# A change to a kernel

A Trainium2 kernel in raw Bass. Each change is traced through the code before it is run; then its result is given, and at the end why.

## The inputs

From the reference program:

~~~python
D_MODEL = 1024
BATCH = 1
SEQ = 1024
DEPTH = 1
CHUNK = 64
POOL_WIDTH = 1024
POOL_WINDOWS = (2, 4, 8, 16)
POOL_GROUPS = len(POOL_WINDOWS)
POOL_GROUP_WIDTH = POOL_WIDTH // POOL_GROUPS
HGRN_WIDTH = 1024
HGRN_EXPAND = 128
HGRN_HEADS = HGRN_WIDTH // HGRN_EXPAND
HGRN_HEAD_V = HGRN_WIDTH // HGRN_HEADS
MIX_WIDTH = POOL_WIDTH + HGRN_WIDTH
IN_WIDTH = 2 * POOL_WIDTH + 4 * HGRN_WIDTH
EPS = 1e-6
MIX_WIDTH_2 = D_MODEL
HEAD_DIM = 64
ATTN_WIDTH = MIX_WIDTH_2 // 2
ATTN_HEADS = ATTN_WIDTH // HEAD_DIM
SGU_WIDTH = MIX_WIDTH_2 - ATTN_WIDTH
SGU_GROUP_DIM = 64
SGU_GROUPS = SGU_WIDTH // SGU_GROUP_DIM
SGU_CHUNK = 128
DILATED_PATTERNS = ((128, 1), (512, 4), (2048, 16))
BLOCK_Q = 128
ROPE_THETA = 500000.0
ROT_DIM = HEAD_DIM // 4
ROT_HALF = ROT_DIM // 2
D_FF = ((8 * D_MODEL // 3 + 255) // 256) * 256
IN_PROJ_WIDTH = 3 * ATTN_WIDTH + 2 * SGU_WIDTH
RMS_EPS = 1e-6
LN_EPS = 1e-5
_drawn_inputs = setup_inputs
def setup_inputs(seed=0):
    out = dict(first_inputs(seed))
    for name, value in second_inputs(seed + 1).items():
        if name != "x":
            out[name + "_2"] = value
    return out
def setup_inputs(seed=0):
    import zlib
    import numpy as np
    out = dict(_drawn_inputs(seed))
    spreads = {}
    factors = {'ada_b': 3.178,
     'pool_scale': 12.975,
     'hgrn_norm_w': 10.055,
     'sgu_ln_gain_2': 6.401,
     'sgu_ln_bias_2': 35.819}
    for name, (base, spread) in spreads.items():
        noise = np.random.default_rng([zlib.crc32(name.encode()), seed]).standard_normal(out[name].shape)
        drawn = base * np.exp(spread * noise) if base else spread * noise
        out[name] = __import__('jax').numpy.asarray(drawn.astype(out[name].dtype))
    for name, factor in factors.items():
        out[name] = (out[name] * factor).astype(out[name].dtype)
    return out
~~~

## The kernel

This version passes the check below. Parts that the changes do not touch are left out, as marked.

~~~python
import math
from contextlib import ExitStack
import numpy as np
import concourse.bass as bass
import concourse.mybir as mybir
F32 = mybir.dt.float32
F32R = mybir.dt.float32r
I32 = mybir.dt.int32
ACT = mybir.ActivationFunctionType
ALU = mybir.AluOpType
AX = mybir.AxisListType
P = 128
D = 1024
S = 1024
KT = D // P
NT = S // P
HALF = 512
PAGE = 1024
HEADS = 8
SPANS = [64, 32, 16, 8, 4, 2, 1]
NL = len(SPANS)
# ... lines 22 to 24 left out
DH = 64
AH = 8
ATT = 512
ROT = 8
SGU_G = 8
D_FF = 2816
FT = D_FF // P
EPS = 1e-6
LN_EPS = 1e-5
# ... lines 34 to 37 left out
ROPE_STEPS = 17
NEG = -1e30
# ... lines 40 to 46 left out
U_HGRN = 0
U_POOL = U_HGRN + 4 * HEADS
U_OUT = U_POOL + 4 * GROUPS
U_IN2 = U_OUT + 16
U_OUT2 = U_IN2 + 20
U_GU = U_OUT2 + 8
# ... lines 53 to 60 stand in the diff
        def sb(name, shape, dt=F32):
            return ctx.enter_context(nc.sbuf_tensor(name, shape, dt))
        def sem(name):
            return ctx.enter_context(nc.semaphore(name))
        h_hi = sb("h_hi", [P, KT, S], F32R)
        h_lo = sb("h_lo", [P, KT, S], F32R)
        w_raw = sb("w_raw", [P, RAW, 1024])
        w_hi = sb("w_hi", [P, 2, 1024], F32R)
        w_lo = sb("w_lo", [P, 2, 1024], F32R)
        arena = sb("arena", [P, 27 * PAGE])
        ident = sb("ident", [P, P])
        ones = sb("ones", [P, P])
        cols = sb("cols", [P, VROWS])
        lvl_mask = sb("lvl_mask", [P, NL, 64], I32)
        st = sb("st", [P, 160])
        psum = ctx.enter_context(nc.psum_tensor("psum", [P, 8, HALF], F32))
        def page(i, n=1):
            return arena[:, i * PAGE:(i + n) * PAGE]
        def tiles(i, n=NT):
            return page(i, n).rearrange("p (t c) -> p t c", c=PAGE)
        def two_banks(slot):
            return psum[:, 2 * slot:2 * slot + 2, :].rearrange("p b n -> p (b n)")
        def col(name, i=0, n=1):
            return cols[:, VROW[name] + i:VROW[name] + i + n]
# ... lines 85 to 90 left out
        ss = st[:, 56:72]
        ms = st[:, 72:80]
        rstd = st[:, 80:88]
        end_decay = st[:, 88:96]
        mean = st[:, 96:104]
        neg_max = st[:, 104:112]
        r_den = st[:, 112:120]
        pos = st[:, 120:128]
        sums = st[:, 128:136]
        den_ = page(24)[:, 0:AH * NT]
        X0 = 0
        ADA = 8
        ACC = 17
        JUNK0 = 20
        ADAB = 21
        GATE_ROW = 26
# ... lines 107 to 113 stand in the diff
        RC = 20
        IDM = ident
# ... lines 116 to 119 left out
        vs_b, u_b, v_b, q_b, k_b = [page(4 * i, 4).rearrange("p (t c) -> p t c", c=ATT) for i in range(5)]
        SPAT, SPAT_T = 20, 21
        ROPE = page(22)
        ROPE_T = [page(23)[:, 0:512], page(23)[:, 512:1024], page(26)[:, 0:512]]
        JUNK3 = page(26)[:, 512:1024]
# ... lines 125 to 131 stand in the diff
        actp = [page(i) for i in range(FT)]
        y_half0 = page(22, 4).rearrange("p (t c) -> p t c", c=HALF)
        y_half1 = page(8, 4).rearrange("p (t c) -> p t c", c=HALF)
        x_mid = [nc.dram_tensor(f"x_mid{i}", [NT, P, D], F32, kind="Internal").ap() for i in range(2)]
        raw_in = [sem(f"raw_in{i}") for i in range(RAW)]
        w_rounded, w_ready, w_used = sem("w_rounded"), sem("w_ready"), sem("w_used")
# ... lines 138 to 146 left out
        sig_done, gsig_done, g_done, vt_done, q_done = (sem("sig_done"), sem("gsig_done"), sem("g_done"),
                                                        sem("vt_done"), sem("q_done"))
        f_done, k_done, fc_done, lf_done, b_done = (sem("f_done"), sem("k_done"), sem("fc_done"),
                                                    sem("lf_done"), sem("b_done"))
        eb_done, end_done, dk_done, ek_done, kdec_done, qe_done = (
            sem("eb_done"), sem("end_done"), sem("dk_done"), sem("ek_done"), sem("kdec_done"), sem("qe_done"))
        d_done, e_done, kl_done, lvl_done, task_full = (sem("d_done"), sem("e_done"), sem("kl_done"),
                                                        sem("lvl_done"), sem("task_full"))
        v_done, kd_done, diag_done, pick_done, s_done = (sem("v_done"), sem("kd_done"), sem("diag_done"),
                                                         sem("pick_done"), sem("s_done"))
        sq_done, ln_done, rs_done, o1_done, o_done = (sem("sq_done"), sem("ln_done"), sem("rs_done"),
                                                      sem("o1_done"), sem("o_done"))
# ... lines 159 to 164 left out
        in2_free, in2_full, lnrow_in, spat_in, bias_in, freq_in = (
            sem("in2_free"), sem("in2_full"), sem("lnrow_in"), sem("spat_in"), sem("bias_in"), sem("freq_in"))
        gelu_done, mean_done, var_done, lnorm = sem("gelu_done"), sem("mean_done"), sem("var_done"), sem("lnorm")
        tril_done, spat_full, spat_tr, sgu_full, sgu_done = (sem("tril_done"), sem("spat_full"), sem("spat_tr"),
                                                             sem("sgu_full"), sem("sgu_done"))
        rope_step, trig_done, rope_done = sem("rope_step"), sem("trig_done"), sem("rope_done")
        s_full, s_moved, max_done, p_done, pt_full, pt_done, pv_full, den_done, ao_done = (
            sem("s_full"), sem("s_moved"), sem("max_done"), sem("p_done"), sem("pt_full"), sem("pt_done"),
            sem("pv_full"), sem("den_done"), sem("ao_done"))
        gate_silu, act_done, out_sent, mixn_done = sem("gate_silu"), sem("act_done"), sem("out_sent"), sem("mixn_done")
        ln2_done = sem("ln2_done")
# ... lines 176 to 255 left out
        def _(pool):
# ... lines 257 to 273 left out
            for s in range(UNITS % 4):
# ... lines 275 to 292 stand in the diff
                wh = w_hi[:, c, kk * HALF:(kk + 1) * HALF]
                wl = w_lo[:, c, kk * HALF:(kk + 1) * HALF]
                pe.matmul(psum[:, t, :], xh, wh, start=start, stop=False)
# ... lines 296 to 327 left out
            V, KD, ATTN, SST = page(B_V), page(B_KD), page(B_ATT), page(B_S)
            def z_unit(u, j, out):
                pe.wait_ge(w_ready, u + 1)
# ... lines 331 to 413 stand in the diff
                pe.wait_ge(pw_in, 32)
                pw = page(PW[g // 2])[:, (g % 2) * HALF:(g % 2 + 1) * HALF].rearrange("p (c d) -> p c d", c=2)
                for dt in range(2):
                    if g:
                        pe.wait_ge(pmix_done, 2 * g + dt - 1)
                    else:
                        pe.wait_ge(o1_done if dt == 0 else ln_done, HEADS)
                    for half in range(2):
                        for c in range(2):
                            mm = pe.matmul(psum[:, 4 + 2 * dt + half, :], pw[:, c, dt * P:(dt + 1) * P],
# ... lines 424 to 438 stand in the diff
                pool_mix(g - 1)
            pool_mix(GROUPS - 1)
            def ring_unit(u, j, s0, start, last, e, n):
                pe.wait_ge(w_ready, u + 1)
                c, slot = u_par(u, j), j_par(j)
# ... lines 444 to 478 left out
            def tm_block(u, first, on_last, free):
                for j in range(4):
                    pe.wait_ge(w_ready, u + (j + 1))
                    for kk in range(2):
                        k = 2 * j + kk
                        for t in range(NT):
                            if k == 0 and free is not None:
                                free(t)
                            mm = tm_rows(j % 2, kk, k, t, k == 0, k == KT - 1)
# ... lines 488 to 491 left out
            with pe.Fori(1, 5) as b:
                tm_block(4 * b + U_IN2, False, in2_full, lambda t: pe.wait_ge(in2_free, 8 * b + (t - 7)))
            pe.wait_ge(in2_free, 40)
            pe.wait_ge(tril_done, 1)
# ... lines 496 to 513 stand in the diff
                    pe.wait_ge(s_moved, n - 1)
                po = DH * (h % 2)
                for c0 in range(0, (i + 1) * P, HALF):
                    c1 = min(c0 + HALF, (i + 1) * P)
                    o = two_banks(n % 2)[:, c0:c1]
                    qh, ql = [x[po:po + DH, h // 2, i * P:(i + 1) * P] for x in (h_hi, h_lo)]
                    kh, kl = [x[po:po + DH, 4 + h // 2, c0:c1] for x in (h_hi, h_lo)]
# ... lines 521 to 524 left out
            def p_t(n):
# ... lines 526 to 528 left out
                for j in range(n // AH + 1):
                    mm = pe.transpose(blocks128(two_banks(2), j), blocks128(probs[n % 4], j), ident[:])
                mm.then_inc(pt_full, 1)
# ... lines 532 to 542 stand in the diff
                if n < N:
                    qk(n)
                if 0 <= n - 2 < N:
# ... lines 546 to 551 stand in the diff
            pe.wait_ge(lo_done, 32)
# ... lines 553 to 573 left out
        def _(act):
# ... lines 575 to 588 left out
            def root(m):
                act.wait_ge(ms_done, m + 1)
                A(ms, ms, ACT.Sqrt).then_inc(sqrt_done, 1)
# ... lines 592 to 600 left out
            for t in range(NT):
# ... lines 602 to 604 left out
                A(page(JUNK0), tiles(X0)[:, t, :], ACT.Square, accum_out=ss[:, t:t + 1]).then_inc(ss_done, 1)
            root(0)
            act.wait_ge(mod_done, 2)
            take_hi(0, lambda k: mul_a[:, k:k + 1], lambda k: mod[:, k:k + 1])
# ... lines 609 to 615 stand in the diff
                    act.wait_ge(fc_done, it)
                A(page(B_SIG), two_banks(0), ACT.Sigmoid).then_inc(sig_done, 1)
                act.wait_ge(w_used, z0 + 2)
# ... lines 619 to 630 left out
            def take_v(it, z0):
                act.wait_ge(w_used, z0 + 3)
                copy(vt, two_banks(0)).then_inc(vt_done, 1)
            def back_a(h):
                act.wait_ge(b_done, h + 1)
# ... lines 636 to 644 stand in the diff
            def back_b(h):
# ... lines 646 to 655 stand in the diff
                return arena[:, bass.ds((MIX + 8 + it) * PAGE, PAGE)]
            front(0, 0)
            A(mix_slot(0), two_banks(1), ACT.Sigmoid).then_inc(gsig_done, 1)
# ... lines 659 to 728 left out
            act.dma_start(LN_ROWS[:, 0:512], ap["sgu_ln_gain_2"][0].partition_broadcast(P)).then_inc(lnrow_in, 16)
            act.dma_start(LN_ROWS[:, 512:1024], ap["sgu_ln_bias_2"][0].partition_broadcast(P)).then_inc(lnrow_in, 16)
# ... lines 731 to 767 stand in the diff
                    w = (n // AH + 1) * P
                    act.wait_ge(max_done, n + 1)
                    A(probs[n % 4][:, 0:w], probs[n % 4][:, 0:w], ACT.Exp, bias=neg_max[:, n % 8:n % 8 + 1],
# ... lines 771 to 778 stand in the diff
            root(4)
            root(5)
# ... lines 781 to 804 left out
        def _(dve):
            TT, TS, STT = dve.tensor_tensor, dve.tensor_scalar, dve.scalar_tensor_tensor
            def stats(m, src, width, eps):
                TS(ms, src, 1.0 / width, eps, ALU.mult, ALU.add).then_inc(ms_done, 1)
                dve.wait_ge(sqrt_done, m + 1)
                dve.reciprocal(rstd, ms).then_inc(rstd_done, 1)
                dve.wait_ge(rstd_done, m + 1)
# ... lines 812 to 862 left out
            TT(gate_row, two_banks(0), page(NPOST), ALU.mult).then_inc(mod_done, 1)
            take_lo(0, lambda k: mul_a[:, k:k + 1], lambda k: mod[:, k:k + 1])
            sig, kk_, bb, qq, qe = page(B_SIG), page(B_K), page(B_B), page(B_Q), page(B_QE)
            b_chunks = bb.rearrange("p (c t) -> p c t", t=P)
            def gate_g(it):
# ... lines 868 to 877 stand in the diff
                dve.wait_ge(lf_done, it + 1)
                for c in range(NT):
                    x = dve.tensor_tensor_scan(b_chunks[:, c, :], ones[:], b_chunks[:, c, :], 0.0, ALU.mult, ALU.add)
                x.then_inc(b_done, 1)
                dve.wait_ge(b_done, it + 1)
                kdt = page(B_KDT)
                TT(kdt.rearrange("p (c t) -> p c t", t=P), b_chunks[:, :, P - 1:P].to_broadcast([P, NT, P]), b_chunks, ALU.subtract).then_inc(dk_done, 1)
                dve.wait_ge(ek_done, it + 1)
                TT(kdt, kdt, kk_, ALU.mult).then_inc(kdec_done, 1)
            def halves(x, w):
# ... lines 888 to 984 stand in the diff
                m = mixp[2 * g + j]
                TT(m, m, two_banks(1), ALU.mult).then_inc(pg_done, 1)
# ... lines 987 to 1008 left out
            def pool_out(g):
                for dt in range(2):
                    dve.wait_ge(pm_full, 2 * g + dt + 1)
                    dve.wait_ge(pg_done, 2 * g + dt + 1)
# ... lines 1013 to 1022 stand in the diff
                pool_gate(g, 0)
                pool_gate(g, 1)
# ... lines 1025 to 1094 left out
            def wrapped(x):
# ... lines 1096 to 1098 left out
                rstep(TT(x, x, wrap, ALU.add))
                rstep(TS(x, x, PI_IN, -PI_IN, ALU.min, ALU.max))
            wrapped(ang)
# ... lines 1102 to 1120 stand in the diff
                        dve.wait_ge(in2_full, 7 * b + t + 1)
                    else:
                        dve.wait_ge(w_used, U_IN2 + 4 * b + 4)
                    if scale is None:
# ... lines 1125 to 1138 stand in the diff
                rstep(TT(tmp[0], tmp[0], tmp[1], ALU.subtract))
                rstep(TT(tmp[1], x2, cos4, ALU.mult))
                rstep(TT(tmp[2], x1, sin4, ALU.mult))
# ... lines 1142 to 1160 stand in the diff
                dve.wait_ge(s_full, n + 1)
                if n >= 4:
                    dve.wait_ge(pt_full, n - 3)
# ... lines 1164 to 1172 stand in the diff
                for t in range(NT):
                    TS(x[:, t, :], x[:, t, :], rstd[:, t:t + 1], None, ALU.mult).then_inc(mixn_done, 1)
# ... lines 1175 to 1203 left out
    bias = np.where(n > 0, np.log(np.maximum(n, 1)), NEG).astype(np.float32)
# ... lines 1205 to 1232 left out
~~~

## The check

Each version is built for the chip and then run in the instruction-level simulator with its race detector on. The run must end, and the outputs must be finite and agree with the reference within bounds. A version can fail by a data race, a semaphore race, a deadlock, NaN or inf, wrong values, a read of memory that it has not written, or a refusal by the build. The simulator fills memory that was never written with NaN and refuses most reads of bytes that still belong to an earlier tile.

## Change 1, to the kernel above

~~~diff
--- before.py
+++ after.py
@@ -53,8 +53,12 @@
 U_DOWN = U_GU + 2 * FT
 UNITS = U_DOWN + FT
 RAW = 4
+TASKS = 13
+SPAN_TASK = [4, 5, 6, 8, 9, 10, 11]
+SPAN_SLOT = [3, 2, 3, 3, 2, 3, 2]
+TASK_U, TASK_O, TASK_MS = 7, 12, 13
 C_U, C_G, C_Q, C_F, C_V, C_GH = 0, 8, 16, 24, 32, 40
-IN2_BLOCKS = [4, 3, 2, 0, 1]
+IN2_BLOCKS = [0, 1, 2, 3, 4]
 def program(nc, ap):
     ctx = ExitStack()
     with ctx:
@@ -107,7 +111,8 @@
         NPOST = 25
         MIX = 0
         B_SIG, B_K, B_B, B_Q, B_QE, B_VT, B_V, B_KDT, B_KD, B_ATT = range(16, 26)
-        B_S, B_D, B_KL, B_QL = 2, 3, 5, 7
+        B_SQ = 7
+        B_S, B_D, B_KL = 2, (3, 4, 7), 5
         U_PAGES = [(16, 21), (17, 18)]
         S_A, S_B = 22, 24
         PW = [23, 19]
@@ -125,7 +130,7 @@
         LN_ROWS = page(24)
         BIAS = page(25)
         probs = [page(16 + i) for i in range(4)]
-        probs_t = [page(0 + i) for i in range(2)]
+        probs_t = [page(22 + i) for i in range(2)]
         att_o = q_b
         POST_ROW = page(24)
         ROW_F = page(26)
@@ -275,18 +280,20 @@
                 split(UNITS // 4, s, False)
         @block.tensor
         def _(pe):
+            def fm_half(c, out, half):
+                o = out[:, half * HALF:(half + 1) * HALF]
+                for k in range(KT):
+                    wh = w_hi[:, c, k * P:(k + 1) * P]
+                    wl = w_lo[:, c, k * P:(k + 1) * P]
+                    xh = h_hi[:, k, half * HALF:(half + 1) * HALF]
+                    xl = h_lo[:, k, half * HALF:(half + 1) * HALF]
+                    pe.matmul(o, wh, xh, start=(k == 0), stop=False)
+                    pe.matmul(o, wh, xl, start=False, stop=False)
+                    mm = pe.matmul(o, wl, xh, start=False, stop=(k == KT - 1))
+                return mm
             def fm_unit(c, out):
-                for half in range(2):
-                    o = out[:, half * HALF:(half + 1) * HALF]
-                    for k in range(KT):
-                        wh = w_hi[:, c, k * P:(k + 1) * P]
-                        wl = w_lo[:, c, k * P:(k + 1) * P]
-                        xh = h_hi[:, k, half * HALF:(half + 1) * HALF]
-                        xl = h_lo[:, k, half * HALF:(half + 1) * HALF]
-                        pe.matmul(o, wh, xh, start=(k == 0), stop=False)
-                        pe.matmul(o, wh, xl, start=False, stop=False)
-                        mm = pe.matmul(o, wl, xh, start=False, stop=(k == KT - 1))
-                return mm
+                fm_half(c, out, 0)
+                return fm_half(c, out, 1)
             def tm_rows(c, kk, k, t, start, stop):
                 xh = h_hi[:, k, t * P:(t + 1) * P]
                 xl = h_lo[:, k, t * P:(t + 1) * P]
@@ -331,83 +338,97 @@
                 fm_unit(j % 2, out).then_inc(w_used, 1)
             def blocks128(x, i):
                 return x[:, i * P:(i + 1) * P]
-            def hgrn_a(h):
+            def task_t0(h):
                 pe.wait_ge(vt_done, h + 1)
-                pe.wait_ge(qe_done, h + 1)
+                pe.wait_ge(eb_done, h + 1)
                 for i in range(NT):
                     mm = pe.transpose(blocks128(two_banks(2), i), blocks128(page(B_VT), i), ident[:])
                 mm.then_inc(task_full, 1)
-            def hgrn_b(h):
+            def task_t1(h):
                 pe.wait_ge(kdec_done, h + 1)
-                pe.wait_ge(eb_done, h + 1)
+                pe.wait_ge(qe_done, h + 1)
                 for i in range(NT):
                     mm = pe.transpose(blocks128(two_banks(3), i), blocks128(page(B_KDT), i), ident[:])
                 mm.then_inc(task_full, 1)
+            def task_diag(h):
                 pe.wait_ge(v_done, h + 1)
                 pe.wait_ge(q_done, h + 1)
                 pe.wait_ge(k_done, h + 1)
                 for i in range(NT):
                     mm = pe.matmul(blocks128(two_banks(2), i), blocks128(page(B_K), i), blocks128(page(B_Q), i), start=True, stop=True)
                 mm.then_inc(task_full, 1)
+            def task_span(h, j):
+                taken = [(kd_done, h + 1), (diag_done, h + 1), (pick_done, NL * h + 1), (pick_done, NL * h + 3),
+                         (s_done, (NT - 1) * h + NT - 1), (pick_done, NL * h + 4), (pick_done, NL * h + 5)][j]
+                pe.wait_ge(*taken)
+                pe.wait_ge(lvl_done, NL * h + j + 1)
+                for i in range(NT):
+                    mm = pe.matmul(blocks128(two_banks(SPAN_SLOT[j]), i), blocks128(page(B_KL + j % 2), i),
+                                   blocks128(page(B_D[j % 3]), i), start=True, stop=True)
+                mm.then_inc(task_full, 1)
+            def task_u(h):
+                pe.wait_ge(pick_done, NL * h + 2)
                 pe.wait_ge(kd_done, h + 1)
-                levels(h, 0, 3)
-            def levels(h, j0, slot):
-                for j in (j0, j0 + 1):
-                    if j >= NL:
-                        continue
-                    pe.wait_ge(lvl_done, NL * h + j + 1)
-                    kl, ql = page(B_KL + j % 2), page(B_QL)[:, (j % 2) * HALF:(j % 2 + 1) * HALF]
-                    for i in range(NT):
-                        mm = pe.matmul(psum[:, 2 * slot + j - j0, i * 64:(i + 1) * 64], blocks128(kl, i),
-                                       ql[:, i * 64:(i + 1) * 64], start=True, stop=True)
+                for i in range(NT - 1):
+                    mm = pe.matmul(blocks128(two_banks(2), i), blocks128(KD, i), blocks128(V, i), start=True, stop=True)
                 mm.then_inc(task_full, 1)
-            def hgrn_c(h):
-                pe.wait_ge(diag_done, h + 1)
-                levels(h, 2, 2)
-                pe.wait_ge(pick_done, NL * h + 2)
-                levels(h, 4, 3)
-                pe.wait_ge(pick_done, NL * h + 4)
-                levels(h, 6, 2)
-                pe.wait_ge(pick_done, NL * h + 6)
-                for i in range(NT - 1):
-                    mm = pe.matmul(blocks128(two_banks(3), i), blocks128(KD, i), blocks128(V, i), start=True, stop=True)
-                mm.then_inc(task_full, 1)
-            def hgrn_d(h):
+            def task_o(h):
                 pe.wait_ge(pick_done, NL * h + NL)
                 pe.wait_ge(s_done, (NT - 1) * h + NT - 1)
                 pe.wait_ge(qe_done, h + 1)
                 for i in range(NT):
-                    mm = pe.matmul(blocks128(two_banks(2), i), blocks128(V, i), blocks128(ATTN, i), start=True, stop=(i == 0))
+                    mm = pe.matmul(blocks128(two_banks(3), i), blocks128(V, i), blocks128(ATTN, i), start=True, stop=(i == 0))
                     if i:
-                        mm = pe.matmul(blocks128(two_banks(2), i), blocks128(SST, i - 1), blocks128(page(B_QE), i), start=False, stop=True)
+                        mm = pe.matmul(blocks128(two_banks(3), i), blocks128(SST, i - 1), blocks128(page(B_QE), i), start=False, stop=True)
                 mm.then_inc(task_full, 1)
+            def task_ms(h):
                 pe.wait_ge(sq_done, h + 1)
                 for half in range(2):
-                    mm = pe.matmul(psum[:, 6 + half, :], ones[:], page(B_QL)[:, half * HALF:(half + 1) * HALF], start=True, stop=True)
+                    mm = pe.matmul(psum[:, 4 + half, :], ones[:], page(B_SQ)[:, half * HALF:(half + 1) * HALF], start=True, stop=True)
                 mm.then_inc(task_full, 1)
+            def head(h, z):
+                z(0, 0)
+                task_t0(h)
+                task_t1(h)
+                z(0, 1)
+                task_diag(h)
+                task_span(h, 0)
+                z(1, 0)
+                task_span(h, 1)
+                z(1, 1)
+                task_span(h, 2)
+                task_u(h)
+                z(2, 0)
+                task_span(h, 3)
+                z(2, 1)
+                task_span(h, 4)
+                z(3, 0)
+                task_span(h, 5)
+                z(3, 1)
+                task_span(h, 6)
+                task_o(h)
+                task_ms(h)
             for j in range(4):
                 if j >= 2:
                     pe.wait_ge(sig_done, 1)
                     pe.wait_ge(g_done, 1)
                 z_unit(j, j, two_banks(j % 2))
             with pe.Fori(1, HEADS) as it:
-                pe.wait_ge(vt_done, it)
-                z_unit(4 * it, 0, two_banks(0))
-                hgrn_a(it - 1)
-                pe.wait_ge(q_done, it)
-                z_unit(4 * it + 1, 1, two_banks(1))
-                hgrn_b(it - 1)
-                pe.wait_ge(sig_done, it + 1)
-                z_unit(4 * it + 2, 0, two_banks(0))
-                hgrn_c(it - 1)
-                pe.wait_ge(g_done, it + 1)
-                z_unit(4 * it + 3, 1, two_banks(1))
-                hgrn_d(it - 1)
-            def pool_unit(g, j):
+                def z_half(j, half):
+                    if half == 0:
+                        pe.wait_ge((vt_done, q_done, sig_done, g_done)[j], it + j // 2)
+                        pe.wait_ge(w_ready, 4 * it + (j + 1))
+                    mm = fm_half(j % 2, two_banks(j % 2), half)
+                    if half:
+                        mm.then_inc(w_used, 1)
+                head(it - 1, z_half)
+            def pool_slot(g, j):
                 if j % 2 == 0:
                     pe.wait_ge(pu_done, 2 * g + j // 2) if g or j else pe.wait_ge(vt_done, HEADS)
                 else:
                     pe.wait_ge(pg_done, 2 * g + j // 2) if g or j > 1 else pe.wait_ge(q_done, HEADS)
+            def pool_unit(g, j):
+                pool_slot(g, j)
                 z_unit(U_POOL + 4 * g + j, j, two_banks(j % 2))
             def pool_mix(g):
                 pe.wait_ge(pd_done, 2 * g + 2)
@@ -424,15 +445,14 @@
                                            page(U_PAGES[g % 2][c])[:, half * HALF:(half + 1) * HALF],
                                            start=(c == 0), stop=(c == 1))
                     mm.then_inc(pm_full, 1)
-            h = HEADS - 1
-            pool_unit(0, 0)
-            hgrn_a(h)
-            pool_unit(0, 1)
-            hgrn_b(h)
-            pool_unit(0, 2)
-            hgrn_c(h)
-            pool_unit(0, 3)
-            hgrn_d(h)
+            def pool_half(j, half):
+                if half == 0:
+                    pool_slot(0, j)
+                    pe.wait_ge(w_ready, U_POOL + j + 1)
+                mm = fm_half(j % 2, two_banks(j % 2), half)
+                if half:
+                    mm.then_inc(w_used, 1)
+            head(HEADS - 1, pool_half)
             for g in range(1, GROUPS):
                 for j in range(4):
                     pool_unit(g, j)
@@ -496,18 +516,11 @@
             for g in range(SGU_G):
                 mm = pe.transpose(blocks128(two_banks(0), g), blocks128(page(SPAT), g), ident[:])
             mm.then_inc(spat_full, 1)
-            pe.wait_ge(spat_tr, 1)
-            pe.wait_ge(ln2_done, 1)
-            for g in range(SGU_G):
-                if g >= 2:
-                    pe.wait_ge(sgu_done, g - 1)
-                pe.matmul(psum[:, 2 + g % 2, :], blocks128(page(SPAT_T), g), vs_b[:, :, g * DH:(g + 1) * DH],
-                          start=True, stop=True).then_inc(sgu_full, 1)
             pe.wait_ge(rope_done, 2)
             transposes(2, lambda t, k: (q_b, k_b)[k // 4][:, t, (k % 4) * P:(k % 4 + 1) * P])
             pe.wait_ge(hi_done, 24)
             pe.wait_ge(lo_done, 24)
-            pe.wait_ge(sgu_done, 8)
+            pe.wait_ge(spat_tr, 1)
             def qk(n):
                 i, h = n // AH, n % AH
                 if n >= 2:
@@ -532,11 +545,11 @@
             def pv(n):
                 i, h = n // AH, n % AH
                 pe.wait_ge(pt_done, n + 1)
-                if i >= 2:
-                    pe.wait_ge(ao_done, i - 1)
+                if n >= AH:
+                    pe.wait_ge(ao_done, (n - AH) // 4 + 1)
                 for j in range(i + 1):
-                    mm = pe.matmul(psum[:, 6 + i % 2, h * DH:(h + 1) * DH], blocks128(probs_t[n % 2], j),
-                                   v_b[:, j, h * DH:(h + 1) * DH], start=(j == 0), stop=(j == i))
+                    mm = pe.matmul(two_banks(3)[:, h * P:(h + 1) * P], blocks128(probs_t[n % 2], j),
+                                   v_b[:, j, (h // 2) * P:(h // 2 + 1) * P], start=(j == 0), stop=(j == i))
                 mm.then_inc(pv_full, 1)
             N = AH * NT
             for n in range(N + 3):
@@ -546,6 +559,13 @@
                     p_t(n - 2)
                 if 0 <= n - 3 < N:
                     pv(n - 3)
+            pe.wait_ge(ln2_done, 1)
+            pe.wait_ge(s_moved, N)
+            for g in range(SGU_G):
+                if g >= 2:
+                    pe.wait_ge(sgu_done, g - 1)
+                pe.matmul(psum[:, 2 + g % 2, :], blocks128(page(SPAT_T), g), vs_b[:, :, g * DH:(g + 1) * DH],
+                          start=True, stop=True).then_inc(sgu_full, 1)
             pe.wait_ge(mixn_done, 2 * NT)
             transposes(3, lambda t, k: (att_o, u_b)[k // 4][:, t, (k % 4) * P:(k % 4 + 1) * P])
             pe.wait_ge(hi_done, 32)
@@ -609,7 +629,7 @@
             bB, qe, vt = page(B_B), page(B_QE), page(B_VT)
             def span_exp(h, j):
                 act.wait_ge(d_done, NL * h + j + 1)
-                A(page(B_D + j % 2), page(B_D + j % 2), ACT.Exp).then_inc(e_done, 1)
+                A(page(B_D[j % 3]), page(B_D[j % 3]), ACT.Exp).then_inc(e_done, 1)
             def front(it, z0):
                 act.wait_ge(w_used, z0 + 1)
                 if not (type(it) is int and it == 0):
@@ -636,9 +656,9 @@
                 A(qe, bB, ACT.Exp).then_inc(eb_done, 1)
                 span_exp(h, 0)
                 span_exp(h, 1)
-                act.wait_ge(task_full, 10 * h + 1)
+                act.wait_ge(task_full, TASKS * h + 1)
                 copy(page(B_V), two_banks(2)).then_inc(v_done, 1)
-                act.wait_ge(task_full, 10 * h + 2)
+                act.wait_ge(task_full, TASKS * h + 2)
                 copy(page(B_KD), two_banks(3)).then_inc(kd_done, 1)
                 span_exp(h, 2)
                 span_exp(h, 3)
@@ -646,10 +666,10 @@
                 for j in range(4, NL):
                     span_exp(h, j)
             def back_c(h):
-                act.wait_ge(task_full, 10 * h + 9)
-                A(page(B_QL), two_banks(2), ACT.Square).then_inc(sq_done, 1)
-                act.wait_ge(task_full, 10 * h + 10)
-                A(page(B_KL), two_banks(3), ACT.Ln, scale=1.0 / P, bias=EPS).then_inc(ln_done, 1)
+                act.wait_ge(task_full, TASKS * h + TASK_O)
+                A(page(B_SQ), two_banks(3), ACT.Square).then_inc(sq_done, 1)
+                act.wait_ge(task_full, TASKS * h + TASK_MS)
+                A(page(B_KL), two_banks(2), ACT.Ln, scale=1.0 / P, bias=EPS).then_inc(ln_done, 1)
                 act.wait_ge(ln_done, h + 1)
                 A(page(B_KL), page(B_KL), ACT.Exp, scale=-0.5).then_inc(rs_done, 1)
             def mix_slot(it):
@@ -731,37 +751,35 @@
             act.dma_start(page(SPAT).rearrange("p (g j) -> p g j", g=SGU_G), ap["sgu_w_spatial_2"][0].rearrange("g i j -> i g j")).then_inc(spat_in, 16)
             act.dma_start(page(25)[:, 0:P], ap["k_tril"]).then_inc(spat_in, 16)
             act.dma_start(ROPE[:, 320:328], ap["k_inv_freq"]).then_inc(freq_in, 16)
+            act.wait_ge(rope_step, ROPE_STEPS)
+            A(ROPE[:, 0:64], ROPE[:, 0:64], ACT.Sin).then_inc(trig_done, 1)
+            A(ROPE[:, 64:128], ROPE[:, 64:128], ACT.Sin).then_inc(trig_done, 1)
+            act.wait_ge(tril_done, 1)
+            act.dma_start(BIAS, ap["k_bias"]).then_inc(bias_in, 16)
             act.wait_ge(spilled[0], 16 * NT)
-            for b, dst in enumerate((vs_b, u_b)):
+            for b, dst in ((3, u_b), (4, vs_b)):
                 for t in range(NT):
                     if t < NT - 1:
                         act.wait_ge(in2_full, 7 * b + t + 1)
                     else:
                         act.wait_ge(w_used, U_IN2 + 4 * b + 4)
-                    kw = {"accum_out": sums[:, t:t + 1]} if b == 0 else {}
+                    kw = {"accum_out": sums[:, t:t + 1]} if b == 4 else {}
                     A(dst[:, t, :], psum[:, t, :], ACT.Gelu, **kw).then_inc(in2_free, 1)
-            act.wait_ge(mean_done, 1)
-            for t in range(NT):
-                if t:
-                    act.wait_ge(var_done, t)
-                A(JUNK3, vs_b[:, t, :], ACT.Square, bias=mean[:, t:t + 1], accum_out=ss[:, t:t + 1]).then_inc(var_done, 1)
-            root(3)
-            act.wait_ge(rope_step, ROPE_STEPS)
-            A(ROPE[:, 0:64], ROPE[:, 0:64], ACT.Sin).then_inc(trig_done, 1)
-            A(ROPE[:, 64:128], ROPE[:, 64:128], ACT.Sin).then_inc(trig_done, 1)
             act.wait_ge(spat_full, 1)
             copy(page(SPAT_T), two_banks(0)).then_inc(spat_tr, 1)
-            act.wait_ge(tril_done, 1)
-            act.dma_start(BIAS, ap["k_bias"]).then_inc(bias_in, 16)
             take_hi(2)
+            def vs_variance():
+                act.wait_ge(mean_done, 1)
+                for t in range(NT):
+                    if t:
+                        act.wait_ge(var_done, t)
+                    A(JUNK3, vs_b[:, t, :], ACT.Square, bias=mean[:, t:t + 1], accum_out=ss[:, t:t + 1]).then_inc(var_done, 1)
             N = AH * NT
             def pt_copy(n):
                 w = (n // AH + 1) * P
                 act.wait_ge(pt_full, n + 1)
                 if n >= 2:
                     act.wait_ge(pv_full, n - 1)
-                else:
-                    act.wait_ge(sgu_full, SGU_G)
                 copy(probs_t[n % 2][:, 0:w], two_banks(2)[:, 0:w]).then_inc(pt_done, 1)
             for n in range(N + 2):
                 if n < N:
@@ -771,8 +789,12 @@
                       accum_out=den_[:, n:n + 1]).then_inc(p_done, 1)
                 if n >= 2:
                     pt_copy(n - 2)
-            for a, (src, row) in enumerate(((att_o, ao_done), (u_b, sgu_done))):
-                act.wait_ge(row, 8)
+                if n == 9:
+                    vs_variance()
+                if n == 12:
+                    root(3)
+            for a, (src, row, n) in enumerate(((att_o, ao_done, 2 * NT), (u_b, sgu_done, SGU_G))):
+                act.wait_ge(row, n)
                 for t in range(NT):
                     act.wait_ge(ss_done, 16 + 8 * a + t)
                     A(JUNK3, src[:, t, :], ACT.Square, accum_out=ss[:, t + 8 * a:t + 8 * a + 1]).then_inc(ss_done, 1)
@@ -868,10 +890,14 @@
                 dve.wait_ge(gsig_done, it + 1)
                 m = arena[:, bass.ds((MIX + 8 + it) * PAGE, PAGE)]
                 TT(m, m, two_banks(1), ALU.mult).then_inc(g_done, 1)
-            def gates(it, i):
+            def gate_f(it, last=None):
+                if last is not None:
+                    dve.wait_ge(task_full, last)
                 dve.wait_ge(sig_done, it + 1)
                 dve.wait_ge(lb_step, 5)
+                i = it
                 TS(sig, sig, one_lb[:, bass.ds(i, 1)], lb[:, bass.ds(i, 1)], ALU.mult, ALU.add).then_inc(f_done, 1)
+            def gates(it):
                 dve.wait_ge(f_done, it + 1)
                 TS(kk_, sig, -1.0, 1.0, ALU.mult, ALU.add).then_inc(k_done, 1)
                 TS(bb, sig, F_MIN, None, ALU.max).then_inc(fc_done, 1)
@@ -888,97 +914,96 @@
                 return x.rearrange("p (n u w) -> p n u w", u=2, w=w)
             def span_d(h, j):
                 w = SPANS[j]
-                d, b4 = halves(page(B_D + j % 2), w), halves(bb, w)
+                d, b4 = halves(page(B_D[j % 3]), w), halves(bb, w)
                 ref = b4[:, :, 0, w - 1:w].to_broadcast([P, S // (2 * w), w])
-                if j >= 2:
-                    dve.wait_ge(lvl_done, NL * h + j - 1)
+                if j >= 3:
+                    dve.wait_ge(task_full, TASKS * h + SPAN_TASK[j - 3])
                 else:
                     dve.wait_ge(qe_done, h + 1)
                 TT(d[:, :, 1, :], b4[:, :, 1, :], ref, ALU.subtract)
                 TT(d[:, :, 0, :], ref, b4[:, :, 0, :], ALU.subtract).then_inc(d_done, 1)
             def span_kq(h, j):
-                w = SPANS[j]
-                e = page(B_D + j % 2)
+                e = page(B_D[j % 3])
                 dve.wait_ge(e_done, NL * h + j + 1)
                 if j >= 2:
-                    dve.wait_ge(task_full, 10 * h + 4 + (j - 2) // 2)
+                    dve.wait_ge(task_full, TASKS * h + SPAN_TASK[j - 2])
                 TT(page(B_KL + j % 2), kk_, e, ALU.mult).then_inc(kl_done, 1)
-                ql = page(B_QL)[:, (j % 2) * HALF:(j % 2 + 1) * HALF].rearrange("p (n w) -> p n w", w=w)
-                TT(ql, halves(qq, w)[:, :, 1, :], halves(e, w)[:, :, 1, :], ALU.mult).then_inc(lvl_done, 1)
+                dve.wait_ge(kl_done, NL * h + j + 1)
+                TT(e, qq, e, ALU.mult).then_inc(lvl_done, 1)
             att3 = page(B_ATT).rearrange("p (i t) -> p i t", t=P)
             def pick(h, j, at):
                 w = SPANS[j]
-                slot = 3 if (j // 2) % 2 == 0 else 2
                 dve.wait_ge(const_in, 32)
                 dve.wait_ge(task_full, at[j][0])
                 dve.wait_ge(pick_done if j else diag_done, at[j][1])
-                to = page(B_ATT).rearrange("p (n u w) -> p n u w", u=2, w=w)[:, :, 1, :]
                 nb = P // (2 * w)
-                data = psum[:, 2 * slot + j % 2, :]
+                data = two_banks(SPAN_SLOT[j])
                 m = lvl_mask[:, j, :]
                 if w == 64:
-                    dve.copy_predicated(to, m.rearrange("p (a c) -> p a c", a=1).to_broadcast([P, NT, 64]),
-                                        data.rearrange("p (i c) -> p i c", c=64)).then_inc(pick_done, 1)
+                    to, data = [x.rearrange("p (n u w) -> p n u w", u=2, w=w)[:, :, 1, :] for x in (page(B_ATT), data)]
+                    m = m.rearrange("p (a c) -> p a c", a=1).to_broadcast([P, NT, 64])
                 else:
-                    to = page(B_ATT).rearrange("p (i n u w) -> p i n u w", i=NT, u=2, w=w)[:, :, :, 1, :]
-                    dve.copy_predicated(to, m.rearrange("p (a n w) -> p a n w", a=1, w=w).to_broadcast([P, NT, nb, w]),
-                                        data.rearrange("p (i n w) -> p i n w", i=NT, w=w)).then_inc(pick_done, 1)
-            def back_1(h):
+                    to, data = [x.rearrange("p (i n u w) -> p i n u w", i=NT, u=2, w=w)[:, :, :, 1, :] for x in (page(B_ATT), data)]
+                    m = m.rearrange("p (a n w) -> p a n w", a=1, w=w).to_broadcast([P, NT, nb, w])
+                dve.copy_predicated(to, m, data).then_inc(pick_done, 1)
+            def states(h):
+                dve.wait_ge(task_full, TASKS * h + TASK_U)
+                dve.wait_ge(end_done, h + 1)
+                sst = page(B_S)
+                for c in range(NT - 1):
+                    u = two_banks(2)[:, c * P:(c + 1) * P]
+                    if c == 0:
+                        dve.tensor_copy(sst[:, 0:P], u).then_inc(s_done, 1)
+                    else:
+                        dve.wait_ge(s_done, (NT - 1) * h + c)
+                        STT(sst[:, c * P:(c + 1) * P], sst[:, (c - 1) * P:c * P], end_decay[:, c:c + 1], u, ALU.mult, ALU.add).then_inc(s_done, 1)
+            def spans(h, gate, f):
+                at = [(TASKS * h + SPAN_TASK[min(j, 6) if j < 5 else 6], NL * h + j if j else h + 1) for j in range(NL)]
+                if type(h) is not int:
+                    at = [tuple(dve.snap(x) for x in a) for a in at]
                 dve.wait_ge(eb_done, h + 1)
                 dve.wait_ge(q_done, h + 1)
                 TT(qe, qe, qq, ALU.mult).then_inc(qe_done, 1)
                 span_d(h, 0)
                 span_d(h, 1)
                 span_kq(h, 0)
+                span_d(h, 2)
                 span_kq(h, 1)
-                span_d(h, 2)
+                dve.wait_ge(task_full, TASKS * h + 3)
+                TT(att3, two_banks(2).rearrange("p (i t) -> p i t", t=P), ident[:].rearrange("p (a t) -> p a t", a=1).to_broadcast([P, NT, P]), ALU.mult).then_inc(diag_done, 1)
+                span_kq(h, 2)
                 span_d(h, 3)
-                dve.wait_ge(task_full, 10 * h + 3)
-                TT(att3, two_banks(2).rearrange("p (i t) -> p i t", t=P), IDM[:].rearrange("p (a t) -> p a t", a=1).to_broadcast([P, NT, P]), ALU.mult).then_inc(diag_done, 1)
-            def back_2(h):
-                at = [(10 * h + (4 + j // 2 if j < NL - 1 else 8), NL * h + j if j else h + 1) for j in range(NL)]
-                if type(h) is not int:
-                    at = [tuple(dve.snap(x) for x in a) for a in at]
-                span_kq(h, 2)
+                pick(h, 0, at)
                 span_kq(h, 3)
                 span_d(h, 4)
+                pick(h, 1, at)
+                gate()
+                span_kq(h, 4)
                 span_d(h, 5)
-                pick(h, 0, at)
-                pick(h, 1, at)
-                span_kq(h, 4)
+                pick(h, 2, at)
+                states(h)
                 span_kq(h, 5)
                 span_d(h, 6)
-                pick(h, 2, at)
                 pick(h, 3, at)
                 span_kq(h, 6)
                 pick(h, 4, at)
+                f()
                 pick(h, 5, at)
-                dve.wait_ge(task_full, 10 * h + 8)
-                dve.wait_ge(end_done, h + 1)
-                sst = page(B_S)
-                for c in range(NT - 1):
-                    u = two_banks(3)[:, c * P:(c + 1) * P]
-                    if c == 0:
-                        dve.tensor_copy(sst[:, 0:P], u).then_inc(s_done, 1)
-                    else:
-                        dve.wait_ge(s_done, (NT - 1) * h + c)
-                        STT(sst[:, c * P:(c + 1) * P], sst[:, (c - 1) * P:c * P], end_decay[:, c:c + 1], u, ALU.mult, ALU.add).then_inc(s_done, 1)
                 pick(h, 6, at)
             def back_3(h):
                 dve.wait_ge(rs_done, h + 1)
                 t1 = page(B_ATT)
-                STT(t1, two_banks(2), col("hgrn_norm_w"), page(B_KL), ALU.mult, ALU.mult).then_inc(o1_done, 1)
+                STT(t1, two_banks(3), col("hgrn_norm_w"), page(B_KL), ALU.mult, ALU.mult).then_inc(o1_done, 1)
                 dve.wait_ge(o1_done, h + 1)
                 dve.wait_ge(g_done, h + 1)
                 m = arena[:, bass.ds((MIX + 8 + h) * PAGE, PAGE)]
                 TT(m, m, t1, ALU.mult).then_inc(o_done, 1)
             gate_g(0)
-            gates(0, 0)
+            gate_f(0)
+            gates(0)
             with dve.Fori(1, HEADS) as it:
-                back_1(it - 1)
-                gate_g(it)
-                back_2(it - 1)
-                gates(it, it)
+                spans(it - 1, lambda: gate_g(it), lambda: gate_f(it, TASKS * (it - 1) + SPAN_TASK[6]))
+                gates(it)
                 back_3(it - 1)
             def pool_gate(g, j):
                 dve.wait_ge(pgs_done, 2 * g + j + 1)
@@ -1013,10 +1038,7 @@
                     m = mixp[2 * g + dt]
                     STT(m, two_banks(2 + dt), col("pool_scale", 2 * g + dt), m, ALU.mult, ALU.mult).then_inc(pmix_done, 1)
             h = HEADS - 1
-            back_1(h)
-            pool_gate(0, 0)
-            back_2(h)
-            pool_gate(0, 1)
+            spans(h, lambda: pool_gate(0, 0), lambda: pool_gate(0, 1))
             back_3(h)
             window(0)
             for g in range(1, GROUPS):
@@ -1102,19 +1124,21 @@
             rstep(TS(ang2, ang, math.pi / 2, None, ALU.add))
             wrapped(ang2)
             assert steps_r[0] == ROPE_STEPS
-            dve.wait_ge(in2_free, NT)
-            TS(mean, sums, -1.0 / ATT, None, ALU.mult).then_inc(mean_done, 1)
-            dve.wait_ge(var_done, NT)
-            stats(3, ss[:, 0:8], ATT, LN_EPS)
-            dve.wait_ge(lnrow_in, 32)
-            for t in range(NT):
-                x = TS(vs_b[:, t, :], vs_b[:, t, :], mean[:, t:t + 1], rstd[:, t:t + 1], ALU.add, ALU.mult)
-            x.then_inc(lnorm, 1)
-            dve.wait_ge(lnorm, 1)
-            row3 = [LN_ROWS[:, a * ATT:(a + 1) * ATT].rearrange("p (a c) -> p a c", a=1).to_broadcast([P, NT, ATT]) for a in range(2)]
-            TT(vs_b, vs_b, row3[0], ALU.mult).then_inc(lnorm, 1)
-            dve.wait_ge(lnorm, 2)
-            TT(vs_b, vs_b, row3[1], ALU.add).then_inc(ln2_done, 1)
+            def vs_mean():
+                dve.wait_ge(in2_free, 40)
+                TS(mean, sums, -1.0 / ATT, None, ALU.mult).then_inc(mean_done, 1)
+            def vs_norm():
+                dve.wait_ge(var_done, NT)
+                stats(3, ss[:, 0:8], ATT, LN_EPS)
+                dve.wait_ge(lnrow_in, 32)
+                for t in range(NT):
+                    x = TS(vs_b[:, t, :], vs_b[:, t, :], mean[:, t:t + 1], rstd[:, t:t + 1], ALU.add, ALU.mult)
+                x.then_inc(lnorm, 1)
+                dve.wait_ge(lnorm, 1)
+                row3 = [LN_ROWS[:, a * ATT:(a + 1) * ATT].rearrange("p (a c) -> p a c", a=1).to_broadcast([P, NT, ATT]) for a in range(2)]
+                TT(vs_b, vs_b, row3[0], ALU.mult).then_inc(lnorm, 1)
+                dve.wait_ge(lnorm, 2)
+                TT(vs_b, vs_b, row3[1], ALU.add).then_inc(ln2_done, 1)
             def in2_copy(b, dst, scale):
                 for t in range(NT):
                     if t < NT - 1:
@@ -1125,14 +1149,11 @@
                         dve.tensor_copy(dst[:, t, :], psum[:, t, :]).then_inc(in2_free, 1)
                     else:
                         TS(dst[:, t, :], psum[:, t, :], scale, None, ALU.mult).then_inc(in2_free, 1)
-            in2_copy(2, v_b, None)
-            in2_copy(3, q_b, DH ** -0.5)
-            in2_copy(4, k_b, None)
-            dve.wait_ge(trig_done, 2)
-            dve.wait_ge(in2_free, 40)
             sin4, cos4 = [x.rearrange("p (t a f) -> p t a f", t=NT, a=1).to_broadcast([P, NT, AH, ROT]) for x in (ang, ang2)]
             tmp = [x.rearrange("p (t h f) -> p t h f", t=NT, h=AH) for x in ROPE_T]
-            for i, x in enumerate((q_b, k_b)):
+            def rotate(i, x):
+                dve.wait_ge(trig_done, 2)
+                dve.wait_ge(in2_free, NT * (i + 1))
                 x1, x2 = [x.rearrange("p t (h d) -> p t h d", d=DH)[:, :, :, a * ROT:(a + 1) * ROT] for a in range(2)]
                 rstep(TT(tmp[0], x1, cos4, ALU.mult))
                 rstep(TT(tmp[1], x2, sin4, ALU.mult))
@@ -1142,19 +1163,30 @@
                 rstep(dve.tensor_copy(x1, tmp[0]))
                 TT(x2, tmp[1], tmp[2], ALU.add).then_inc(rope_done, 1)
                 dve.wait_ge(rope_done, i + 1)
-            for g in range(SGU_G):
-                dve.wait_ge(sgu_full, g + 1)
-                ug = u_b[:, :, g * DH:(g + 1) * DH]
-                STT(ug, psum[:, 2 + g % 2, :].rearrange("p (t c) -> p t c", c=DH), col("sgu_b_spatial_2", g), ug,
-                    ALU.add, ALU.mult).then_inc(sgu_done, 1)
+            in2_copy(0, q_b, DH ** -0.5)
+            rotate(0, q_b)
+            in2_copy(1, k_b, None)
+            rotate(1, k_b)
+            in2_copy(2, v_b, None)
+            def spatial():
+                for g in range(SGU_G):
+                    dve.wait_ge(sgu_full, g + 1)
+                    ug = u_b[:, :, g * DH:(g + 1) * DH]
+                    STT(ug, psum[:, 2 + g % 2, :].rearrange("p (t c) -> p t c", c=DH), col("sgu_b_spatial_2", g), ug,
+                        ALU.add, ALU.mult).then_inc(sgu_done, 1)
             take_lo(2)
             dve.wait_ge(bias_in, 16)
-            def attended(i):
-                dve.wait_ge(pv_full, AH * (i + 1))
-                dve.reciprocal(r_den, den_[:, AH * i:AH * (i + 1)]).then_inc(den_done, 1)
-                dve.wait_ge(den_done, i + 1)
-                TT(att_o[:, i, :].rearrange("p (h d) -> p h d", d=DH), psum[:, 6 + i % 2, :].rearrange("p (h d) -> p h d", d=DH),
-                   r_den.rearrange("p (h a) -> p h a", a=1).to_broadcast([P, AH, DH]), ALU.mult).then_inc(ao_done, 1)
+            def attended(m):
+                i, hh = m // 2, m % 2
+                dve.wait_ge(pv_full, 4 * m + 4)
+                dve.reciprocal(r_den[:, 4 * hh:4 * hh + 4], den_[:, 4 * m:4 * m + 4]).then_inc(den_done, 1)
+                dve.wait_ge(den_done, m + 1)
+                for a in range(2):
+                    o = att_o[:, i, hh * 256:(hh + 1) * 256].rearrange("p (e a d) -> p e a d", a=2, d=DH)[:, :, a, :]
+                    src = psum[:, 6 + hh, :].rearrange("p (e a x d) -> p e a x d", a=2, x=2, d=DH)[:, :, a, a, :]
+                    r = r_den[:, 4 * hh:4 * hh + 4].rearrange("p (e a x) -> p e a x", a=2, x=1)[:, :, a, :].to_broadcast([P, 2, DH])
+                    x = TT(o, src, r, ALU.mult)
+                x.then_inc(ao_done, 1)
             for n in range(AH * NT):
                 i = n // AH
                 w = (i + 1) * P
@@ -1164,9 +1196,15 @@
                 TT(probs[n % 4][:, 0:w], two_banks(n % 2)[:, 0:w], BIAS[:, PAGE - w:PAGE], ALU.add).then_inc(s_moved, 1)
                 dve.wait_ge(s_moved, n + 1)
                 dve.reduce_max(neg_max[:, n % 8:n % 8 + 1], probs[n % 4][:, 0:w], AX.X, negate=True).then_inc(max_done, 1)
-                if n % AH == 4 and i:
-                    attended(i - 1)
-            attended(NT - 1)
+                if n >= 6 and n % 4 == 2:
+                    attended((n - 6) // 4)
+                if n == 8:
+                    vs_mean()
+                if n == 12:
+                    vs_norm()
+            attended(2 * NT - 2)
+            attended(2 * NT - 1)
+            spatial()
             for a, x in enumerate((att_o, u_b)):
                 dve.wait_ge(ss_done, 24 + 8 * a)
                 stats(4 + a, ss[:, 8 * a:8 * a + 8], ATT, EPS)
~~~

### Trace

1. Contents of the diff, in order.
   - Constants: TASKS 13, SPAN_TASK, SPAN_SLOT, TASK_U/O/MS, IN2_BLOCKS.
   - Pages: B_SQ = 7, B_D = (3,4,7), probs_t moved to 22 and 23.
   - PE: fm_half, split head tasks and interleaved z halves; spatial matmuls moved after attention; pv output layout over banks 6 and 7, with ao_done counted per half row.
   - ACT: task_full counts, Square/Ln banks, in2 blocks 3 and 4, vs_variance at n = 9, root(3) at n = 12.
   - DVE: spans, states and gate_f order; vs_mean at n = 8, vs_norm at n = 12; q, k, v first; attended per half; spatial at the end.

2. Task numbering. head issues t0=1, t1=2, diag=3, span0=4, span1=5, span2=6, u=7, span3=8, span4=9, span5=10, span6=11, o=12, ms=13. SPAN_TASK [4,5,6,8,9,10,11] and TASK_U/O/MS = 7/12/13 agree. For h=0 pick(2) waits 6; for h=7 the ms wait is 91+13 = 104, the final count.

3. PSUM slots. Slot 3 goes t1, span0, span2, span3, span5, o. The guards are kd_done, pick 1, pick 3, pick 4 and pick 7 in turn. Slot 2 goes t0, diag, span1, u, span4, span6, ms, guarded by v_done, diag_done, pick 2, s_done 7h+7, pick 5, and pick 7 through o. Each guard names the last reader, so no bank is overwritten early. For the next head, t1 waits qe_done h+1, which DVE issues after back_3 has waited o1_done.

4. Span pages. Spans use D pages 3, 4, 7, 3, 4, 7, 3. span_d(3) waits task 4, span_d(5) waits task 6, span_d(6) waits task 8: each is the PE reader of that page. KL page j%2 waits span j-2. `TT(e, qq, e)` waits kl_done, so the in-place write follows the KL read. B_SQ on page 7 is written after task o, and span_d(h,2) comes after back_3, whose rs_done follows ms. Closed.

5. Does the interleave cycle? DVE's gate_f waits task 11; span6 needs pick 4, already issued, and z(3,0) needs g_done, already given. states waits task 7, needing pick 2. Nothing circular is printed. The order of the ACT loop around take_v, back_b and the Q copy is left out, so no finding rests on it.

6. pick reads `[..., 1, :]` of the full 128-column blocks; previously the compacted Q gave the same columns. The masks keep shapes [P,8,64] and [P,8,nb,w]. These match the destination views.

7. Second layer projection. Before, vs,u,v,q,k used columns 4,3,2,0,1; now blocks 0..4 go to q,k,v,u,vs. The consumers agree. in2_free reaches 8, 16, 24, 32, 40 in block order; PE's wait 8b+t-7 at b=1,t=0 is 1, and at b=4,t=7 is 32. rotate(0) waits 8 and rotate(1) waits 16. trig_done comes from ACT before its in2 blocks. Balanced.

8. spat_tr is now waited after transposes(2). Do those transposes overwrite slot 0? Their banks are left out, but the old code placed `sgu_done, 8` after them although sgu used banks 2 and 3, and later qk needs slots 0 and 1. The printed lines therefore prove no overlap with slot 0, nor exclude it.

9. Attention output. Head h writes 128 columns at h*128 of banks 6-7; the wanted half is h%2. The source view (e a x d) indexed a,a picks it, and r_den index 4hh+2e+a agrees. pv(8) waits ao_done 1 and pv(12) waits 2. attended(1) at n=10 waits pv_full 8, which PE reaches with s_moved 9 or more. attended(15) waits 64. No deadlock and no bank shared.

10. vs_variance and vs_norm handshakes. DVE gives mean_done after n=8; ACT consumes it after exp 9 and pt_copy(7). DVE at n=12 waits var_done 8, then sqrt_done from root(3), which ACT issues after exp 12. DVE had already incremented max_done 13, so both proceed.

11. What memory does the moved vs_norm read? `row3 = [LN_ROWS[:, a * ATT:(a + 1) * ATT]...` and `LN_ROWS = page(24)`. Yet `den_ = page(24)[:, 0:AH * NT]`, the first 64 columns of that same page, and ACT writes `accum_out=den_[:, n:n + 1]` with each Exp. Formerly vs_norm finished its reads before attention; now it runs after n=12. By then den_[0..12] has replaced the first 13 LN gain values. root(3) and max_done 14 order those writes before the DVE read, so this by itself gives stale gains, hence wrong values, not a race.

12. The load itself: `act.dma_start(LN_ROWS[:, 0:512], ...).then_inc(lnrow_in, 16)`. The printed wait on lnrow_in is DVE's `dve.wait_ge(lnrow_in, 32)`, now inside vs_norm at n=12. Formerly that wait preceded ln2_done, the sgu matmuls and everything in attention, so Exp 0 was ordered behind the DMA.
    Now ACT's Exp for n=0 waits max_done 1, whose chain goes through s_full, rope, bias_in and hi/lo_done; none includes lnrow_in. The Trainium skill states that a DMA's data is known to have landed only once its completion semaphore has the full increment; issue from the ACT queue orders nothing. So the DMA write of page 24 columns 0..511 and ACT's writes of den_[0..12] are unordered writes to the same bytes.

13. Remaining places. probs_t on pages 22/23 overwrites ROPE and ROPE_T only after rope_done 2, through PE and pt_full. The final spatial matmuls wait s_moved 64 for banks 2-3, and DVE reads u_b after in2_free 40. Both close.

14. Weighing. The page 24 overlap is present on every schedule. The DMA and Exp accumulator writes at n=0, likely unordered, come before the corrupted gains are consumed at n=12, and the detector looks for exactly this. If it judged only overlap in time, the forecast would shift to wrong values in the gated branch. The forecast is a data race on page 24.

Verdict before the run: it fails with a data race (chance of passing: 4 in 100).

### Result

The version failed with a data race.

~~~text
RaceCondition: Single-core race (core 0)
READ(st) without proper synchronization with prior op WRITE(st) which is DVE instruction #940, but this READ is only synchronized with DVE instructions through #938.
Prior Instruction I-8413 : DVE Reciprocal wait:S[pv_full]>=60 out=[dt.float32@st_set+112:[[160, 128], [1, 4]]] in=[dt.float32@arena_set+24632:[[27648, 128], [1, 4]]]  update:S[den_done]++1
Current Instruction I-8415 : DVE TensorTensor wait:S[den_done]>=15 out=[dt.float32@arena_set+15872:[[27648, 128], [128, 2], [1, 64]]] in=[dt.float32@psum_set+3072:[[4096, 128], [256, 2], [1, 64]], dt.float32@st_set+112:[[160, 128], [2, 2], [0, 64]]] op=AluOpType.mult 
~~~

## Trying a fix

The prior Reciprocal waits pv_full 60 and writes r_den[0:4] (st+112), so it is `attended(14)`; the current TensorTensor waits den_done 15 and reads r_den. The loop calls `attended((n - 6) // 4)` at n = 6, 10, ..., 62, hence m = 0 to 14, and the added `attended(2 * NT - 2)` is m = 14 again. Its Reciprocal makes den_done 16, but its wait for 15 is already met by the first call. The tail must hold only m = 15; dropping the extra call also brings ao_done to 16. Step 11's overlap still stands: den_[0..12] replaces LN gains before vs_norm reads them. It needs separate storage; page 26 columns 0..63 lie in ROPE_T[2], idle after rope_done 2, and JUNK3 likely keeps that page reserved through attention.

~~~diff
--- before.py
+++ after.py
@@ -102,5 +102,5 @@
         pos = st[:, 120:128]
         sums = st[:, 128:136]
-        den_ = page(24)[:, 0:AH * NT]
+        den_ = page(26)[:, 0:AH * NT]
         X0 = 0
         ADA = 8
@@ -1203,5 +1203,4 @@
                 if n == 12:
                     vs_norm()
-            attended(2 * NT - 2)
             attended(2 * NT - 1)
             spatial()
~~~

Each den_done wait now counts its own Reciprocal, and den_done and ao_done both end at 16. Exp 0 follows rope_done 2 through PE, s_full and max_done, so the new den_ columns do not meet live ROPE_T data, and the LN gains stay whole until vs_norm. The risk is a left-out early load of ROW_F into page 26, or a left-out wait that counted ao_done the old way. Both seem less likely than a pass. Chance of passing: 84 in 100.

The patched version passed the check.

The run confirms the patch as a whole: the repeated index was a fault and nothing behind it fails; the patched version was not run on a chip. It cures the fault and gives up no overlap and no part of the change. Neither hunk was run alone, so the harm of the old `den_` place is not proven. That page 26 stays free through attention was in part a guess at left-out lines. No other printed place needs mending.

## Why change 1 failed

A wait whose count is computed from an index, as `dve.wait_ge(den_done, m + 1)` is, orders the read behind its own producer only if at most `m` increments come before that producer's. The Trainium skill says of the Vector engine that program order does not make a same-engine read-after-write safe. Before the change the loop called `attended(i - 1)` for rows 0 to 6 and the tail called row 7, each once.

A chip is exposed too. The repeated reciprocals equal the old ones, but `attended(15)` waits for 16, met before its own reciprocal, and may read values left by `attended(13)`. ACT's wait for `ao_done` 16 can likewise pass before `attended(15)` finishes, since increments total 17. Neither effect was run.

The trace in hindsight. The forecast was right but reached by a wrong cause. Step 12's page 24 race decided it. Step 9 checked `attended(1)` and "attended(15) waits 64" and missed that index 14 is called twice.
Step 14, "The forecast is a data race on page 24", is false: the race is on `r_den` in `st`. Step 11, "max_done 14", is false: Exp 12 waits for 13, and DVE has given only 13 before `vs_norm`.
Step 12's "none includes lnrow_in" rested in part on left-out lines. The run reached the repeated call with no page 24 report, so the detector found no such race.
Step 11's overwritten gains remain a second fault by the code, its values not run. The patched version lacks it, with `den_` on page 26. Step 8's doubt about slot 0 stays unprinted.

To carry over. When a per-row step is split into halves and called partly inside a loop, list every index the loop and the trailing calls produce; where the waits compute their count from the index, a repeated index puts the counting semaphore one ahead of them.
